# A change to a kernel

A Trainium2 kernel in Tile. Each change is traced through the code before it is run; then its result is given, and at the end why.

## The inputs

From the reference program:

~~~python
D_MODEL = 1024
BATCH = 1
SEQ = 256
DEPTH = 2
GRID_W = 64
NA_HEADS = 8
NA_HEAD_DIM = 64
NA_WIN_R = 8
NA_WIN_C = 16
NA_W = NA_HEADS * NA_HEAD_DIM
MLA_HEADS = 4
MLA_Q_RANK = 384
MLA_KV_RANK = 256
MLA_NOPE = 128
MLA_ROPE = 64
MLA_V = 128
MLA_QK = MLA_NOPE + MLA_ROPE
MLA_W = MLA_HEADS * MLA_V
GQA_HEADS = 8
GQA_KV_HEADS = 2
GQA_HEAD_DIM = 64
GQA_WINDOW = 128
GQA_Q_W = GQA_HEADS * GQA_HEAD_DIM
GQA_KV_W = GQA_KV_HEADS * GQA_HEAD_DIM
BLOCK = 128
N_BRANCH = 3
D_FF = 2816
CONV_W = 3
ROPE_THETA = 10000.0
EPS = 1e-6
NEG_INF = -1e30
IN_SPLITS = (3 * NA_W, MLA_Q_RANK, MLA_KV_RANK, MLA_ROPE, GQA_Q_W, 2 * GQA_KV_W, N_BRANCH * D_MODEL)
IN_W = 3 * NA_W + MLA_Q_RANK + MLA_KV_RANK + MLA_ROPE + GQA_Q_W + 2 * GQA_KV_W + N_BRANCH * D_MODEL
CTX_LEN = 256
HEAD_DIM = 64
ATTN_DIM = D_MODEL // 2
N_Q_HEADS = ATTN_DIM // HEAD_DIM
N_KV_HEADS = N_Q_HEADS // 4
Q_PER_KV = N_Q_HEADS // N_KV_HEADS
KV_DIM = N_KV_HEADS * HEAD_DIM
GMLP_DIM = D_MODEL - ATTN_DIM
def setup_inputs(seed=0):
    out = dict(first_inputs(seed))
    for name, value in second_inputs(seed + 1).items():
        if name != "x":
            out[name + "_2"] = value
    return out
def setup_inputs(seed=0):
    import zlib
    import numpy as np
    out = dict(_drawn_inputs(seed))
    spreads = {}
    factors = {'norm1_g': 2.704,
     'b_gate': 8.0,
     'na_rpb': 3.493,
     'mla_qa_g': 8.0,
     'mla_kva_g': 6.903,
     'gqa_sink': 8.0,
     'norm1_g_2': 4.273,
     'q_norm_g_2': 8.0,
     'k_norm_g_2': 8.0,
     'gmlp_norm_g_2': 6.998,
     'b_spatial_2': 7.148,
     'norm2_g_2': 2.85}
    for name, (base, spread) in spreads.items():
        noise = np.random.default_rng([zlib.crc32(name.encode()), seed]).standard_normal(out[name].shape)
        drawn = base * np.exp(spread * noise) if base else spread * noise
        out[name] = __import__('jax').numpy.asarray(drawn.astype(out[name].dtype))
    for name, factor in factors.items():
        out[name] = (out[name] * factor).astype(out[name].dtype)
    return out
~~~

## The kernel

This version passes the check below. Parts that the changes do not touch are left out, as marked.

~~~python
import math
from contextlib import ExitStack, nullcontext
from functools import partial
import numpy as np
import concourse.bass as bass
import concourse.tile as tile
from concourse import mybir
from concourse.masks import make_identity
F32 = mybir.dt.float32
F32R = mybir.dt.float32r
I32 = mybir.dt.int32
AF = mybir.ActivationFunctionType
ALU = mybir.AluOpType
AX = mybir.AxisListType
PSUM = bass.MemoryType.PSUM
P = 128
D = 1024
T = 256
TE = T + 2
KD = D // P
L = 2
EPS = 1e-6
NEG = -1e30
FF = 2816
KF = FF // P
EARLY = 2
NT = 6
NT2 = 4
NKF = 5
NP = 4
PACT = (False, False, False, False)
PIN = (True, True, True, True)
WV2 = (0.4, 1.0)
NMR = 2
MOFF = 200
PIPE = 1
WV = (0.35, 0.9, 0.4)
R1 = ((0.0, 1.0, 0.0, 1.0), (0.0, 1.0, 0.0, 1.0))
R2 = (1.0, 1.0, 2.0)
SWAP16 = [i ^ 16 for i in range(32)]
def program(tc, A, out, stop=None):
    nc = tc.nc
    V, S, G, PE = nc.vector, nc.scalar, nc.gpsimd, nc.tensor
    count = [0]
    def mk(pool, shape, dtype=F32, tag=None, bufs=None):
        count[0] += 1
        kw = {} if bufs is None else {"bufs": bufs}
        return pool.tile(shape, dtype, tag=tag, name=f"{tag}_{count[0]}", **kw)
    top = ExitStack()
    with top:
        cp = top.enter_context(tc.tile_pool(name="cp", bufs=1))
        up = top.enter_context(tc.tile_pool(name="up", bufs=8))
        wp = top.enter_context(tc.tile_pool(name="wp", bufs=5))
        sp = top.enter_context(tc.tile_pool(name="sp", bufs=4))
        pa = top.enter_context(tc.tile_pool(name="pa", bufs=4, space=PSUM))
        pss = top.enter_context(tc.tile_pool(name="pss", bufs=2, space=PSUM))
        pst = top.enter_context(tc.tile_pool(name="pst", bufs=1, space=PSUM))
        pso = top.enter_context(tc.tile_pool(name="pso", bufs=1, space=PSUM))
        def acc():
            return mk(pa, [P, 512], tag="acc")
        def small(shape, dtype=F32, tag="sm", bufs=4):
            return mk(sp, shape, dtype, tag=tag, bufs=bufs)
        def u8(shape, dtype=F32):
            return mk(up, shape, dtype, tag="u8")
        xx = mk(cp, [P, KD, 2 * T], tag="xx")
        def const(key, pool=cp):
            t = mk(pool, list(A[key].shape), tag="c_" + key, bufs=1)
            nc.sync.dma_start(t, A[key])
            return t
        par1 = const("par1")
        for k in range(0, KD, 2):
            nc.sync.dma_start(xx[:, k : k + 2, 0:T], A["xT"][:, k : k + 2, :])
        ident = mk(cp, [P, P], tag="ident")
        make_identity(nc, ident)
        ones = mk(cp, [P, P], tag="ones")
        V.memset(ones, 1.0)
        mhalf = mk(cp, [P, 16], tag="mhalf")
        V.memset(mhalf, -0.5)
        last_lo, pin = [None], [None]
        def load_w(ap, *cuts, by_piece=False):
            raw = mk(wp, [P, 2048], tag="raw", bufs=3)
            if not by_piece:
                nc.sync.dma_start(raw[:, : cuts[-1]], ap)
            pieces, a = [], 0
            for b in cuts:
                if by_piece:
                    nc.sync.dma_start(raw[:, a:b], ap[:, a:b])
                hi = mk(wp, [P, 1024], F32R, tag="hi")
                lo = mk(wp, [P, 1024], F32R, tag="lo")
                S.copy(hi[:, : b - a], raw[:, a:b])
                with tc.issue_after(pin[0].ins) if pin[0] is not None else nullcontext():
                    last_lo[0] = V.tensor_sub(lo[:, : b - a], raw[:, a:b], hi[:, : b - a].bitcast(F32))
                pieces.append((hi, lo))
                a = b
            tick()
            return pieces
        def mm3(ps, a, b, start, stop):
            PE.matmul(ps, a[0], b[0], start=start, stop=False)
            PE.matmul(ps, a[0], b[1], start=False, stop=False)
            return PE.matmul(ps, a[1], b[0], start=False, stop=stop)
        def at(pair, *ix):
            return pair[0][ix], pair[1][ix]
        def mm_w(ps, piece, c0, kts, x, start=True, stop=True):
            for k in range(kts):
                c = c0 + k * P
                ins = mm3(ps, at(piece, slice(None), slice(c, c + P)), x(k), start and k == 0, stop and k == kts - 1)
            return ins
        def mm_pair(pss2, pieces, x, order=range(KD), late=2):
            for part in (order[: KD - late], order[KD - late :]):
                for ps, piece in zip(pss2, pieces):
                    for k in part:
                        mm3(ps, at(piece, slice(None), slice(k * P, k * P + P)), x(k), k == order[0], k == order[-1])
        def split(src, hi, lo, scale=None):
            if scale is None:
                S.copy(hi, src)
                return V.tensor_sub(lo, src, hi.bitcast(F32))
            else:
                S.activation(hi, src, AF.Copy, scale=scale)
                return V.scalar_tensor_tensor(lo, src, scale, hi.bitcast(F32), op0=ALU.mult, op1=ALU.subtract)
        def rsqrt(src, shape, scale, eps):
            n = int(np.prod(shape[1:]))
            kw = {"bufs": 2} if n > 8 else {}
            big = "L" if n > 8 else ""
            v = small(shape, tag="rs_v" + big, **kw)
            V.tensor_scalar(v, src, scale, eps, op0=ALU.mult, op1=ALU.add)
            y = small(shape, tag="rs_y" + big, **kw)
            G.tensor_tensor(y, v, mhalf[:, :n] if len(shape)==2 else mhalf[:, :n].rearrange('p (a b) -> p a b', b=shape[2]), op=ALU.pow)
            return y
        def rows_of(col, row):
            ps = mk(pso, [P, 512], tag="o")
            for b in range(2):
                dg = mk(sp, [P, P], tag="diag", bufs=2)
                last = V.tensor_scalar_mul(dg, ident, col[:, b : b + 1])
                PE.matmul(ps[:, b * P : (b + 1) * P], ones, dg, start=True, stop=True)
            S.copy(row, ps[:, 0:T])
            return last
        def square_sum(pool, bufs, srcs, scales=None):
            total = mk(pool, [P, T], tag="nt", bufs=bufs)
            for k, src in enumerate(srcs):
                dst = total if k == 0 else mk(pool, [P, T], tag="nt", bufs=bufs)
                S.activation(dst, src, AF.Square, scale=1.0 if scales is None else scales[:, k : k + 1])
                if k:
                    V.tensor_add(total, total, dst)
            return total
        def col_sums(*totals):
            ps = mk(pso, [P, 512], tag="o")
            for i, total in enumerate(totals):
                for b in range(2):
                    o = 4 * i + 2 * b
                    PE.matmul(ps[:, o : o + 2], total[:, b * P : (b + 1) * P], ones[:, 0:2], start=True, stop=True)
            return ps[:, 0 : 4 * len(totals) : 2]
        def rms_cols(total, dim):
            return rsqrt(col_sums(total), [P, 2], 1.0 / dim, EPS)
        glob = {}
        frow = mk(cp, [P, 3, T], tag="frow")
        csil = mk(cp, [P, 2, D], tag="csil")
        mods = [[mk(cp, [P, KD, 2], tag=f"mods{l}{i}") for i in range(6)] for l in range(L)]
        for t in mods[1][2:]:
            V.memset(t, 0.0)
        def silu_rows():
            th = u8([P, 2, D])
            nc.sync.dma_start(csil, A["cvec"])
            for i in range(2):
                S.activation(th[:, i, :], csil[:, i, :], AF.Tanh, scale=0.5)
                V.tensor_scalar(th[:, i, :], th[:, i, :], 1.0, 0.5, op0=ALU.add, op1=ALU.mult)
                V.tensor_mul(csil[:, i, :], csil[:, i, :], th[:, i, :])
        def mod_tasks():
            for l in range(L):
                for m in range(48):
                    part = small([P, 2], tag="mpart", bufs=2)
                    for half in range(2):
                        w = mk(cp, [P, 512], tag="mraw", bufs=NMR)
                        nc.sync.dma_start(w, A["w_mod"][l, m, half])
                        for i in range(2 if l == 0 or m < 16 else 1):
                            junk = mk(cp, [P, 512], tag="mjunk", bufs=1)
                            V.tensor_tensor_reduce(out=junk, in0=w, in1=csil[:, i, half * 512 : half * 512 + 512],
                                                   op0=ALU.mult, op1=ALU.add, scale=1.0,
# ... lines 178 to 182 left out
        def mod_step():
            with tc.high_priority(offset=-MOFF), tc.issue_after(last_lo[0].ins):
                next(mod, None)
        def tick():
            mod_state[1] += mod_state[2]
            while mod_state[1] >= 1.0:
                mod_state[1] -= 1.0
                mod_state[0] += 1
                mod_step()
        def mod_until(n):
            while mod_state[0] < n:
                mod_state[0] += 1
                mod_step()
        def mod_rate(r):
            mod_state[2] = r
        def stream():
            return u8([P, KD, TE], F32R), u8([P, KD, TE], F32R)
        def cut(s):
            return slice(s * T, (s + 1) * T)
        def mod_rows(pool, bufs, row, a, sh, s, h):
            for k in range(KD):
                t = mk(pool, [P, T], tag="nt", bufs=bufs)
                V.scalar_tensor_tensor(t, xx[:, k, cut(s)], a[:, k, s : s + 1], row, op0=ALU.mult, op1=ALU.mult)
                hi, lo = h[0][:, k, 0:T], h[1][:, k, 0:T]
                S.activation(hi, t, AF.Identity, bias=sh[:, k, s : s + 1])
                V.scalar_tensor_tensor(lo, t, sh[:, k, s : s + 1], hi.bitcast(F32), op0=ALU.add, op1=ALU.subtract)
        def raw_shift(sh, s, e):
            b = sh[:, :, s].unsqueeze(2).to_broadcast([P, KD, TE - T])
            S.copy(e[0][:, :, T:], b)
            V.tensor_sub(e[1][:, :, T:], b, e[0][:, :, T:].bitcast(F32))
        def raw_tile(a, s, e, k):
            return split(xx[:, k, cut(s)], e[0][:, k, 0:T], e[1][:, k, 0:T], a[:, k, s : s + 1])
        def scale_of(md, g, i):
            a = mk(cp, [P, KD, 2], tag="modA", bufs=3)
            V.scalar_tensor_tensor(a, md[i], 1.0,
                                   g.unsqueeze(2).to_broadcast([P, KD, 2]), op0=ALU.add, op1=ALU.mult)
            return a
        def run(gen):
            for _ in gen:
                pass
        def chain(*gens):
            for g in gens:
                yield from g
        def weave(main, side, ratio):
            due = 0.0
            for _ in main:
                due += ratio
                while due >= 1.0:
                    next(side, None)
                    due -= 1.0
            run(side)
        def pipelined(steps):
            held = {}
            for i in range(len(steps) + PIPE):
                if i < len(steps):
                    held[i] = steps[i][0]()
                if i >= PIPE:
                    steps[i - PIPE][1](held.pop(i - PIPE))
                    yield
        def softmax_tail(p, src, bias, scale=1.0, sink=None, on_act=False):
            sm = small([P, 1], tag="sum")
            S.activation(p, src, AF.Exp, bias=bias, scale=scale, accum_out=sm)
            if sink is not None:
                e = small([P, 1], tag="esink", bufs=3)
                S.activation(e, sink, AF.Exp, bias=bias)
                s2 = small([P, 1], tag="sum2", bufs=3)
                V.tensor_add(s2, sm, e)
                sm = s2
            r = small([P, 1], tag="rsum")
            V.reciprocal(r, sm)
            if on_act:
                S.activation(p, p, AF.Copy, scale=r)
            else:
                V.tensor_scalar_mul(p, p, r)
            return p
        def transposed(pool, p, n):
            pt = mk(pool, [P, n, P], tag="ptS", bufs=4)
            ps = mk(pst, [P, 512], tag="pt")
            for k in range(n):
                PE.transpose(ps[:, k * P : (k + 1) * P], p[:, k * P : (k + 1) * P], ident)
            S.copy(pt, ps[:, : n * P].rearrange("p (k q) -> p k q", q=P))
            return pt
        def heads_out(po, pts, v, n):
            for k in range(n):
                for i in range(2):
                    PE.matmul(po[64 * i : 64 * i + 64, :], v(k, i), pts[i][:, k, :], start=k == 0, stop=k == n - 1)
        def rope(z, dst, C, Sg, pool, bufs):
            n = z.shape[-1]
            sw = mk(pool, [P, n], tag="nt", bufs=bufs)
            V.stream_shuffle(sw, z, SWAP16)
            t = mk(pool, [P, n], tag="nt", bufs=bufs)
            V.tensor_mul(t, z, C)
            V.tensor_mul(sw, sw, Sg)
            V.tensor_add(dst, t, sw)
        def block1():
            with ExitStack() as st:
                kp = st.enter_context(tc.tile_pool(name="b1", bufs=2))
                def accumulate(total, src, k, scales=None):
                    dst = total if k == 0 else mk(kp, [P, T], tag="nt", bufs=NT)
                    S.activation(dst, src, AF.Square, scale=1.0 if scales is None else scales[:, k : k + 1])
                    if k:
                        V.tensor_add(total, total, dst)
                def pair8():
                    return u8([P, KD, T], F32R), u8([P, KD, T], F32R)
                def half4():
                    t = u8([P, 2, 4, T], F32R)
                    return t[:, 0], t[:, 1]
                def norm(g):
                    e, h = pair8(), pair8()
                    total = mk(kp, [P, T], tag="nt", bufs=NT)
                    for k in range(KD):
                        x = xx[:, k, 0:T]
                        split(x, e[0][:, k, :], e[1][:, k, :], g[:, k : k + 1])
                        sq = total if k == 0 else mk(kp, [P, T], tag="nt", bufs=NT)
                        S.activation(sq, x, AF.Square)
                        if k:
                            V.tensor_add(total, total, sq)
                    row = mk(kp, [P, T], tag="row")
                    last = rows_of(rms_cols(total, D), row)
                    if PIN[0]:
                        pin[0] = last
                    for k in range(KD):
                        t = mk(kp, [P, T], tag="nt", bufs=NT)
                        V.scalar_tensor_tensor(t, xx[:, k, 0:T], g[:, k : k + 1], row, op0=ALU.mult, op1=ALU.mult)
                        split(t, h[0][:, k, :], h[1][:, k, :])
                    return e, h, row
                for l in range(L):
                    pr = par1[:, l, :]
                    n1g, n2g = pr[:, 0:8], pr[:, 8:16]
                    bgate, qag, kvag = pr[:, 16:40], pr[:, 40:43], pr[:, 43:45]
                    cw, cb, sink = pr[:, 45:177], pr[:, 177:221], pr[:, 221:229]
                    def wi(c):
                        return load_w(A["w_in"][l, c], 1024, 2048)
                    def ztile(piece, x, tag=None):
                        ps = acc()[:, :T] if tag is None else mk(pss, [P, 512], tag="s")[:, :T]
                        mm_w(ps, piece, 0, KD, lambda k: at(x, slice(None), k, slice(None)))
                        return ps
                    def zpair(w, x):
                        ps = [acc()[:, :T] for _ in range(2)]
                        mm_pair(ps, w, lambda k: at(x, slice(None), k, slice(None)))
                        return ps
                    mod_rate(R1[l][0])
                    w0 = load_w(A["w_in"][l, 0], 1024, 2048, by_piece=l == 0)
                    if l == 0:
                        ropec, gmask = const("rope", kp), const("gmask", kp)
                        C, Sg = ropec[:, 0, :], ropec[:, 1, :]
                        glob["fing"], glob["par2"] = const("fing"), const("par2")
                    hb = small([P, 24], tag="hb", bufs=2)
                    V.tensor_scalar_mul(hb, bgate, 0.5)
                    e, h, row = norm(n1g)
                    cz, mg = xx[:, 0:5, T:], xx[:, :, T:]
                    pe = mk(kp, [P, 3, T], tag="pe", bufs=1)
                    qpe, kpe = pe[:, 0:2, :], pe[:, 2, :]
                    for c in range(3):
                        w = wi(c) if c else w0
                        first = zpair(w, e) if c == 0 else None
                        for mi in range(2):
                            j = 2 * c + mi
                            if c < EARLY:
                                V.tensor_mul(cz[:, j, :], first[mi] if first else ztile(w[mi], e), row)
                            elif j < 5:
                                S.copy(cz[:, j, :], ztile(w[mi], h))
                            else:
                                rope(ztile(w[mi], h), kpe, C, Sg, kp, NT)
                    def latent_norm(lo, hi, g):
                        dst = half4()
                        lrow = mk(kp, [P, T], tag="row")
                        rows_of(rms_cols(square_sum(kp, NT, [cz[:, j, :] for j in range(lo, hi)]), P * (hi - lo)), lrow)
                        for j in range(lo, hi):
                            t = mk(kp, [P, T], tag="nt", bufs=NT)
                            V.scalar_tensor_tensor(t, cz[:, j, :], g[:, j - lo : j - lo + 1], lrow, op0=ALU.mult, op1=ALU.mult)
                            split(t, dst[0][:, j - lo, :], dst[1][:, j - lo, :])
                        return dst
                    cq = latent_norm(0, 3, qag)
                    ckv = latent_norm(3, 5, kvag)
                    def na_qk(dst, c0, scale):
                        for c in range(2):
                            w = wi(c0 + c)
                            for mi in range(2):
                                ps = ztile(w[mi], h)
                                split(ps, dst[0][:, 2 * c + mi, :], dst[1][:, 2 * c + mi, :], scale)
                            yield
                    def na_v(nav):
                        for c in range(2):
                            w = wi(7 + c)
                            for b in range(2):
                                ps = acc()[:, :T]
                                for k in range(KD):
                                    mm3(ps, at(h, slice(None), k, slice(b * P, (b + 1) * P)),
                                        at(w[k // 4], slice(None), slice(k % 4 * T, k % 4 * T + T)), k == 0, k == KD - 1)
                                S.copy(nav[:, b, c * T : (c + 1) * T], ps)
                            yield
                    def gqa_proj(gq, gk, gv):
                        for c in range(2):
                            w = wi(9 + c)
                            for mi in range(2):
                                qz = mk(kp, [P, T], tag="nt", bufs=NT)
                                S.activation(qz, ztile(w[mi], h), AF.Copy, scale=0.125)
                                rope(qz, qz, C, Sg, kp, NT)
                                split(qz, gq[0][:, 2 * c + mi, :], gq[1][:, 2 * c + mi, :])
                            yield
                        w = wi(11)
                        kz = mk(kp, [P, T], tag="nt", bufs=NT)
                        rope(ztile(w[0], h), kz, C, Sg, kp, NT)
# ... lines 387 to 402 left out
                    sc_mla = 192.0 ** -0.5
                    w = load_w(A["w_uq0"][l], 768, 1536)
                    xq = lambda k: at(cq, slice(None), k, slice(None))
                    xkv = lambda k: at(ckv, slice(None), k, slice(None))
                    for j in range(4):
                        ps = acc()[:, :T]
                        mm_w(ps, w[j // 2], j % 2 * 384, 3, xq)
                        S.activation(qn[:, j, :], ps, AF.Copy, scale=sc_mla)
                    w = load_w(A["w_uq1"][l], 768)
                    for j in range(2):
                        ps = acc()[:, :T]
# ... lines 414 to 416 left out
                        rope(qz, qpe[:, j, :], C, Sg, kp, NT)
                    w = load_w(A["w_ukv"][l], 1024, 2048)
                    for j in range(4):
                        ps = acc()[:, :T]
# ... lines 421 to 428 left out
                    def y_out(ps, y, j):
                        split(ps, y[0][:, j, :], y[1][:, j, :])
                    def mla_attn(y):
                        hold = {}
                        def front(j, b):
                            r0, bs = 64 * (j % 2), slice(b * P, (b + 1) * P)
                            ps = mk(pss, [P, 512], tag="s")[:, :T]
                            PE.matmul(ps, qn[:, j, bs], kn[:, j, :], start=True, stop=False)
                            PE.matmul(ps, qpe[r0 : r0 + 64, j // 2, bs], kpe[r0 : r0 + 64, :], start=False, stop=True)
                            nm = small([P, 1], tag="nm")
                            V.tensor_reduce(nm, ps, axis=AX.X, op=ALU.max, negate=True)
                            return softmax_tail(mk(kp, [P, T], tag="p", bufs=NP), ps, nm, on_act=PACT[1])
                        def back(p, j, b):
                            hold[b] = transposed(kp, p, 2)
                            if b == 1:
                                po = mk(pso, [P, 512], tag="o")[:, :T]
                                for c in range(2):
                                    for k in range(2):
                                        PE.matmul(po[:, c * P : (c + 1) * P], mv[:, k, j * P : (j + 1) * P], hold[c][:, k, :],
                                                  start=k == 0, stop=k == 1)
                                y_out(po, y, j)
                        return pipelined([(partial(front, j, b), partial(back, j=j, b=b)) for j in range(4) for b in range(2)])
                    def scores(q, k, rs, j, kj, b):
                        ps = mk(pss, [P, 512], tag="s")[:, :T]
                        mm3(ps, at(q, rs, j, slice(b * P, (b + 1) * P)), at(k, rs, kj, slice(None)), True, True)
                        return ps
                    def heads(front, back):
                        return pipelined([(partial(front, j, i, b), partial(back, j=j, i=i, b=b))
                                          for j in range(4) for b in range(2) for i in range(2)])
                    def head_back(y, v, hold):
                        def back(p, j, i, b):
                            if i == 0 and b == 0:
                                hold["po"] = mk(pso, [P, 512], tag="o")[:, :T]
                            hold[i] = transposed(kp, p, 2)
                            if i == 1:
                                heads_out(hold["po"][:, b * P : (b + 1) * P], hold, lambda k, i: v(k, j, i), 2)
                                if b == 1:
                                    y_out(hold["po"], y, j)
                        return back
                    def na_attn(y):
                        hold = {}
                        def front(j, i, b):
# ... lines 471 to 480 left out
                            V.tensor_scalar_mul(nm, mx, -1.0)
                            return softmax_tail(s2, s2, nm, on_act=PACT[2])
                        return heads(front, head_back(y, lambda k, j, i: nav[:, k, (2 * j + i) * 64 : (2 * j + i) * 64 + 64], hold))
                    def gqa_attn(y, gq, gk, gv):
                        def front(j, i, b):
                            hd = j + 4 * i
                            ps = scores(gq, gk, slice(64 * i, 64 * i + 64), j, 0, b)
                            s2 = mk(kp, [P, T], tag="p", bufs=NP)
                            mx = small([P, 1], tag="mx")
                            V.tensor_tensor_reduce(out=s2, in0=ps, in1=gmask[:, b, :], op0=ALU.add, op1=ALU.max,
                                                   scale=1.0, scalar=NEG, accum_out=mx)
                            nm = small([P, 1], tag="nm")
                            V.tensor_scalar(nm, mx, sink[:, hd : hd + 1], -1.0, op0=ALU.max, op1=ALU.mult)
                            return softmax_tail(s2, s2, nm, sink=sink[:, hd : hd + 1], on_act=PACT[0])
                        return heads(front, head_back(y, lambda k, j, i: gv[:, k, 64 * i : 64 * i + 64], {}))
                    def merge(br, y, mg, first):
                        xy = lambda k: at(y, slice(None), k, slice(None))
                        w = None
                        for c in range(4):
                            wg = wi(12 + 4 * br + c)
                            gt = mk(kp, [P, 2, T], tag="gt")
                            for mi in range(2):
                                j = 8 * br + 2 * c + mi
                                S.activation(gt[:, mi, :], ztile(wg[mi], h), AF.Tanh, scale=0.5, bias=hb[:, j : j + 1])
                            yield
                            if c % 2 == 0:
                                w = load_w(A["w_br"][l, br, c // 2], 1024, 2048)
                            for mi in range(2):
                                ps = acc()[:, :T]
                                mm_w(ps, w[c % 2], mi * 512, 4, xy)
                                g, m = gt[:, mi, :], mg[:, 2 * c + mi, :]
                                if first:
                                    V.scalar_tensor_tensor(m, g, 1.0, ps, op0=ALU.add, op1=ALU.mult)
                                else:
                                    V.scalar_tensor_tensor(g, g, 1.0, ps, op0=ALU.add, op1=ALU.mult)
                                    G.tensor_add(m, m, g)
                            yield
                    if l == 0:
                        silu_rows()
                    mod_rate(R1[l][1])
                    yg, naq, nak = half4(), half4(), half4()
                    weave(gqa_attn(yg, gq, gk, gv), chain(na_qk(naq, 3, 0.125), na_qk(nak, 5, 1.0), na_v(nav)), WV[0])
                    ym = half4()
                    weave(mla_attn(ym), merge(2, yg, mg, True), WV[1])
                    yn = half4()
                    weave(na_attn(yn), merge(1, ym, mg, False), WV[2])
                    run(merge(0, yn, mg, False))
                    mh = pair8()
                    for j in range(KD):
                        split(mg[:, j, :], mh[0][:, j, :], mh[1][:, j, :], 0.5)
                    for c in range(4):
                        w = load_w(A["w_out"][l, c], 1024, 2048)
                        first = zpair(w, mh) if c == 0 else None
                        for mi in range(2):
                            j = 2 * c + mi
                            V.tensor_add(xx[:, j, 0:T], xx[:, j, 0:T], first[mi] if first else ztile(w[mi], mh))
                    if stop == f"mix{l}":
                        return
                    w0 = load_w(A["w_up"][l, 0], 1024, 2048)
                    e, h, row = norm(n2g)
                    f = []
                    def conv(ps, t):
                        y = mk(kp, [P, T], tag="p", bufs=4)
                        S.activation(y, ps, AF.Identity, scale=cw[:, 44 + t : 45 + t], bias=cb[:, t : t + 1])
                        V.scalar_tensor_tensor(y[:, 1:T], ps[:, 0 : T - 1], cw[:, t : t + 1], y[:, 1:T], op0=ALU.mult, op1=ALU.add)
                        V.scalar_tensor_tensor(y[:, 0 : T - 1], ps[:, 1:T], cw[:, 88 + t : 89 + t], y[:, 0 : T - 1], op0=ALU.mult, op1=ALU.add)
                        return y
                    mod_rate(R1[l][2])
                    for j in range(KF):
                        if j % 4 == 0:
                            f.append(half4())
                        w = load_w(A["w_up"][l, j], 1024, 2048) if j else w0
                        y = []
                        first = zpair(w, e) if j == 0 else None
                        for mi in range(2):
                            ps = first[mi] if first else ztile(w[mi], e if j < EARLY else h, "s" if j % 3 == 2 else None)
                            if j < EARLY:
                                u = mk(kp, [P, T], tag="nt", bufs=NT)
                                V.tensor_mul(u, ps, row)
                                ps = u
                            y.append(conv(ps, mi * KF + j))
                        a, g = y
                        S.activation(g, g, AF.Gelu_apprx_tanh)
                        V.tensor_mul(a, a, g)
                        split(a, f[-1][0][:, j % 4, :], f[-1][1][:, j % 4, :])
                    mod_rate(R1[l][3])
                    if l == L - 1:
                        mod_until(32)
                        nc.sync.dma_start(xx[:, :, T:], A["ctxT"])
                    for m in range(KD):
                        ps = acc()[:, :T]
                        for half in range(2):
                            w = load_w(A["w_down"][l, m, half], 768, 1408)
                            for i, (k0, kn_) in enumerate(((0, 6), (6, 5))):
                                k0 += half * 11
                                glob["last_mm"] = mm_w(ps, w[i], 0, kn_, lambda k: at(f[(k0 + k) // 4], slice(None), (k0 + k) % 4, slice(None)),
                                     start=k0 == 0, stop=k0 == 17)
                        V.tensor_add(xx[:, m, 0:T], xx[:, m, 0:T], ps)
                        if l == L - 1:
                            accumulate(frow[:, 0, :], xx[:, m, 0:T], m)
                            accumulate(frow[:, 1, :], xx[:, m, 0:T], m, glob["fing"])
                            if m == 0:
                                for k in range(KD):
                                    accumulate(frow[:, 2, :], xx[:, k, T:], k)
                                rows_of(rms_cols(frow[:, 2, :], D), frow[:, 2, :])
                                a1 = scale_of(mods[0], glob["par2"][:, 0, 0:8], 1)
                                hc = stream()
                                mod_rows(kp, NT, frow[:, 2, :], a1, mods[0][0], 1, hc)
                                al = mk(cp, [P, KD, 2], tag="modA", bufs=3)
                                V.tensor_mul(al, a1, glob["fing"].unsqueeze(2).to_broadcast([P, KD, 2]))
                    if stop == f"ffn{l}":
                        return
                e = stream()
                raw_shift(mods[0][0], 0, e)
                wk = load_w(A["w_in2"][0, 2], 1024, 2048)
                for k in range(KD):
                    raw_tile(al, 0, e, k)
                glob["start"] = hc, e, al, wk
        def final_rows():
            ps = col_sums(frow[:, 0, :], frow[:, 1, :])
            v = small([P, 4], tag="fv", bufs=1)
            V.tensor_scalar_add(v[:, 0:2], ps[:, 0:2], D * EPS)
            V.scalar_tensor_tensor(v[:, 2:4], v[:, 0:2], EPS, ps[:, 2:4], op0=ALU.mult, op1=ALU.add)
            r = rsqrt(v, [P, 4], 1.0 / D, 0.0)
            last = rows_of(r[:, 2:4], frow[:, 1, :])
            if PIN[1]:
                pin[0] = last
            rows_of(r[:, 0:2], frow[:, 0, :])
        def block2():
            with ExitStack() as st:
                kp = st.enter_context(tc.tile_pool(name="b2", bufs=2, reuse_waits="tile"))
                mod_rate(R2[0])
                axial = const("axial", kp)
                sel2 = const("sel2", kp)
                LAT, CTX, BOTH = slice(0, T), slice(T, 2 * T), slice(0, 2 * T)
                def u8p():
                    return u8([P, 4, 512], F32R), u8([P, 4, 512], F32R)
                def tmp():
                    return mk(kp, [P, 512], tag="kf", bufs=NKF)
                def half(pairs, k, cols):
                    t = pairs[k // 4]
                    return t[0][:, k % 4, cols], t[1][:, k % 4, cols]
                def add_square(total, s, k):
                    dst = total if k == 0 else mk(kp, [P, T], tag="nt", bufs=NT2)
                    S.activation(dst, xx[:, k, cut(s)], AF.Square)
                    if k:
                        V.tensor_add(total, total, dst)
                def total_tile():
                    return mk(kp, [P, T], tag="tot", bufs=2)
                def mm_x(ps, piece, x, n):
                    mm_w(ps[:, 0:n], piece, 0, KD, lambda k: at(x, slice(None), k, slice(0, n)))
                def finish(ps, row, dst, func):
                    b = small([P, 1], tag="shb")
                    S.copy(b, ps[:, T : T + 1])
                    V.tensor_mul(dst, ps[:, 0:T], row)
                    S.activation(dst, dst, func, bias=b)
                lat = None
                for l in range(L):
                    last = l == L - 1
                    pr = glob["par2"][:, l, :]
                    n1g, n2g = pr[:, 0:8], pr[:, 8:16]
                    qg, kg, gng = pr[:, 16:18], pr[:, 18:20], pr[:, 68:72]
                    md = mods[l]
                    N = T if last else 2 * T
                    NB = N // P
# ... lines 646 to 652 left out
                    def tables(g):
                        tab = mk(kp, [P, 2, T], tag="tabs", bufs=1)
                        for s in range(2):
                            V.tensor_scalar_mul(tab[:, s, :], axial[:, s, :], g[:, s : s + 1])
                        return tab
                    def head_rms(z, nb):
                        n = nb * P
                        sq = tmp()
                        S.activation(sq[:, :n], z[:, :n], AF.Square)
                        po = mk(pso, [P, 512], tag="o")
                        for b in range(nb):
                            PE.matmul(po[:, 2 * b : 2 * b + 2], sq[:, b * P : (b + 1) * P], sel2, start=True, stop=True)
                        return rsqrt(po[:, 0 : 2 * nb].rearrange("p (a b) -> p a b", b=2), [P, nb, 2], 1.0 / 64, EPS)
                    def rot(z, tab, n, g):
                        rope(z[:, 0:T], z[:, 0:T], tab[:, 0, :], tab[:, 1, :], kp, NT2)
                        if n > T:
                            S.activation(z[:, T:n], z[:, T:n], AF.Copy, scale=g[:, 0:1])
# ... lines 670 to 673 left out
                    def z_lat(piece, z):
                        ps = acc()
                        mm_x(ps, piece, e, TE)
                        finish(ps, row_l, z[:, LAT], AF.Identity)
                    def z_lat2(w, zz):
                        ps = [acc(), acc()]
                        mm_pair([p[:, 0:TE] for p in ps], w, lambda k: at(e, slice(None), k, slice(0, TE)))
                        return lambda: [finish(p, row_l, z[:, LAT], AF.Identity) for p, z in zip(ps, zz)]
                    def z_ctx(piece, z):
                        ps = acc()
                        mm_x(ps, piece, hc, T)
                        S.copy(z[:, CTX], ps[:, 0:T])
                    def k_done(kf):
                        rk = head_rms(kf, 4)
                        rot(kf, tables(kg), 512, kg)
                        po = mk(pso, [P, 512], tag="o")
                        for b in range(4):
                            kb = mk(kp, [P, 2, 64], tag="kb", bufs=1)
                            V.tensor_copy(kb, rk[:, b, :].unsqueeze(2).to_broadcast([P, 2, 64]))
                            PE.matmul(po[:, b * P : (b + 1) * P], kb.rearrange("p a b -> p (a b)"), ident, start=True, stop=True)
                        V.tensor_mul(kf, kf, po)
                        split(kf, *kk)
                    def v_done(vt):
                        ps = mk(pst, [P, 512], tag="pt")
                        for b in range(4):
                            PE.transpose(ps[:, b * P : (b + 1) * P], vt[:, b * P : (b + 1) * P], ident)
                        S.copy(vv, ps.rearrange("p (k q) -> p k q", q=P))
                    def q_done(j, z):
                        V.tensor_scalar_mul(sc[:, j, 0:NB, :], head_rms(z, NB), 0.125)
                        rot(z, qtab, N, qg)
                        split(z[:, :N], q[0][:, j, full], q[1][:, j, full])
                    if l == 0:
# ... lines 706 to 712 left out
                        done = z_lat2(wk, zs)
                        wq = load_w(A["w_in2"][l, 0], 1024, 2048)
                        done()
                        for i in range(2):
# ... lines 717 to 724 left out
                    else:
# ... lines 726 to 728 left out
                        ins = rows_of(rms_cols(tot[0], D), row_l)
                        if PIN[2]:
                            pin[0] = ins
                        done = z_lat2(wk, zs)
                        wq = load_w(A["w_in2"][l, 0], 1024, 2048)
                        qtab = tables(qg)
                        done()
# ... lines 736 to 748 left out
                    if l == 0:
                        for k in range(KD):
                            V.scalar_tensor_tensor(xx[:, k, LAT], xx[:, k, LAT], glob["fing"][:, k : k + 1], frow[:, 0, :], op0=ALU.mult, op1=ALU.mult)
                    w = load_w(A["w_in2"][l, 1], 1024, 2048)
                    for mi in range(2):
                        z = tmp()
# ... lines 755 to 759 left out
                    for c in range(2):
                        w = load_w(A["w_in2"][l, 5 + c], 1024, 2048)
                        for b in range(NB):
                            ps = acc()[:, :T]
# ... lines 764 to 781 left out
                    def u_tasks():
                        for c in range(2):
                            w = load_w(A["w_in2"][l, 3 + c], 1024, 2048)
                            for mi in range(2):
                                ps = acc()
                                for s in streams:
                                    mm_x(ps[:, cut(s)], w[mi], (hl, hc)[s], T)
                                S.activation(u[:, 2 * c + mi, full], ps[:, full], AF.Gelu_apprx_tanh)
                                yield
                    gm = []
                    def mix_tasks():
                        gm[:] = u8p()
                        for g in range(4):
                            ps = acc()[:, :N]
                            for b in range(NB):
                                PE.matmul(ps[:, b * P : (b + 1) * P], vg[:, b, g * P : (g + 1) * P], wsT[:, g, :], start=True, stop=True)
                            t = tmp()
                            V.scalar_tensor_tensor(t[:, :N].rearrange("p (a b) -> p a b", b=P), ps.rearrange("p (a b) -> p a b", b=P),
# ... lines 800 to 805 left out
                    def attn():
                        hold = {}
                        def front(j, side, i, b):
                            rs, bb, nk = slice(64 * i, 64 * i + 64), 2 * side + b, (512, T)[side]
                            ps = mk(pss, [P, 512], tag="s")[:, :nk]
                            mm3(ps, at(q, rs, j, slice(bb * P, (bb + 1) * P)), at(kk, rs, slice(side * T, 512)), True, True)
                            nm = small([P, 1], tag="nm")
                            V.tensor_reduce(nm, ps, axis=AX.X, op=ALU.max, negate=True)
                            s = sc[:, j, bb, i : i + 1]
                            nm2 = small([P, 1], tag="nm2")
                            V.tensor_mul(nm2, nm, s)
                            return softmax_tail(tmp()[:, :nk], ps, nm2, scale=s, on_act=PACT[3])
                        def back(p, j, side, i, b):
                            if i == 0 and b == 0:
                                hold["po"] = mk(pso, [P, 512], tag="o")[:, :T]
                            n = (4, 2)[side]
                            hold[i] = transposed(kp, p, n)
                            if i == 1:
                                heads_out(hold["po"][:, b * P : (b + 1) * P], hold,
                                          lambda k, i: vv[:, 2 * side + k, 64 * i : 64 * i + 64], n)
                                if b == 1:
                                    split(hold["po"], ya[0][:, j, cut(side)], ya[1][:, j, cut(side)])
                        return pipelined([(partial(front, j, s, i, b), partial(back, j=j, side=s, i=i, b=b))
                                          for j in range(4) for s in streams for b in range(2) for i in range(2)])
                    def update(m, ps, i, cols):
                        for s in range(cols.start // T, cols.stop // T):
                            V.scalar_tensor_tensor(xx[:, m, cut(s)], ps[:, s * T - cols.start : s * T - cols.start + T],
                                                   md[i][:, m, s : s + 1], xx[:, m, cut(s)], op0=ALU.mult, op1=ALU.add)
                    mod_until(80)
                    def out_half(part, x, use, by_stream=False):
                        for c in range(2):
                            w = load_w(A["w_out2"][l, part, c], 1024, 2048)
                            if part == 0 and c == 1:
                                glob["w1"] = load_w(A["w_ff1"][l, 0], 1024, 2048)
                            for cols in [cut(s) for s in streams] if by_stream and c else [full]:
                                for mi in range(4):
                                    ps = acc()[:, : cols.stop - cols.start]
                                    mm_w(ps, w[mi // 2], mi % 2 * 512, 4, lambda k: at(x, slice(None), k, cols))
                                    use(4 * c + mi, ps, cols)
                                    yield
                    def gate(m, ps, cols):
                        update(m, ps, 2, cols)
# ... lines 848 to 850 left out
                    else:
                        run(u_tasks())
                    mod_rate(R2[1])
                    ya = u8p()
                    weave(attn(), fill, WV2[l])
                    def products(ap, x, cols_list, use, first=None):
                        w = ap if isinstance(ap, list) else load_w(ap, 1024, 2048)
                        for cols in cols_list:
                            if first:
# ... lines 860 to 868 left out
                    sides = [cut(s) for s in streams]
                    a2 = scale_of(md, n2g, 4)
                    es = [stream() for s in streams]
                    tot = [total_tile() for s in streams]
                    for s in streams:
                        raw_shift(sh2, s, es[s])
                    def mixed(m, ps, cols):
                        update(m, ps, 2, cols)
                        for s in range(cols.start // T, cols.stop // T):
                            raw_tile(a2, s, es[s], m)
                            add_square(tot[s], s, m)
                    run(out_half(0, ya, mixed, True))
                    rows = [frow[:, s, :] for s in streams]
                    for s in streams:
                        ins = rows_of(rms_cols(tot[s], D), rows[s])
                    if PIN[3]:
                        pin[0] = ins
                    if stop == f"att{l}":
                        return
                    mod_rate(R2[2])
                    for qq in range(4):
                        r8 = [u8p(), u8p()]
                        for c in range(4):
                            w = load_w(A["w_ff1"][l, 4 * qq + c], 1024, 2048) if qq + c else glob["w1"]
                            for s in streams:
                                first = [acc(), acc()] if qq == 0 and c == 0 else None
# ... lines 895 to 914 left out
                        def down(mi, ps, cols):
                            m = 2 * c + mi
                            update(m, ps, 5, cols)
                            if end and last:
                                nc.sync.dma_start(out[:, m, :], xx[:, m, LAT])
                            elif end:
                                for s in range(cols.start // T, cols.stop // T):
                                    if s == 0:
                                        raw_tile(al, 0, lat[0], m)
                                    add_square(tot[s], s, m)
                        for c in range(4):
                            if c == 3 and end and not last:
                                w2 = load_w(A["w_ff2"][l, qq, c], 1024, 2048)
                                wk = load_w(A["w_in2"][l + 1, 2], 1024, 2048)
                            else:
                                w2 = None
# ... lines 931 to 939 left out
def chunks(w, width):
    k, m = w.shape
    return np.ascontiguousarray(w.reshape(k // P, P, m // width, width).transpose(2, 1, 0, 3)).reshape(m // width, P, -1)
def tiles_of(w, n):
    k, m = w.shape
    t = w.reshape(k // P, P, m // (n * P), n, P).transpose(2, 1, 3, 0, 4)
    return np.ascontiguousarray(t).reshape(m // (n * P), P, -1)
def cols(v):
    return v.reshape(-1, P).T
def lay(a):
# ... lines 950 to 957 left out
    zc = np.concatenate([
# ... lines 959 to 961 left out
        np.arange(3008, 6080)])
    z = [a["w_in"][l][:, zc] for l in range(L)]
    o["w_in"] = np.stack([np.concatenate([tiles_of(w[:, :1792], 2), chunks(w[:, 1792:2304], 256), tiles_of(w[:, 2304:], 2)]) for w in z])
    qc = np.concatenate([np.arange(192 * h, 192 * h + 128) for h in range(4)])
    pc = np.concatenate([192 * h + 128 + perm for h in range(4)])
# ... lines 967 to 973 left out
    uc = np.concatenate([np.concatenate([j * P + np.arange(P), FF + j * P + np.arange(P)]) for j in range(KF)])
    o["w_up"] = np.stack([tiles_of(a["w_up"][l][:, uc], 2) for l in range(L)])
    o["w_down"] = np.stack([np.stack([chunks(a["w_down"][l][i * 1408 : (i + 1) * 1408], 128) for i in range(2)], axis=1) for l in range(L)])
    sink = lambda l: np.repeat(a["gqa_sink"][l][None, :], P, axis=0)
# ... lines 978 to 998 left out
    inv = (np.float32(10000.0) ** (-np.arange(16, dtype=f4) / f4(16))).astype(f4)
    row, col = (np.arange(T) // 64).astype(f4), (np.arange(T) % 64).astype(f4)
    ang = np.concatenate([row[:, None] * inv, row[:, None] * inv, col[:, None] * inv, col[:, None] * inv], axis=1)
    o["axial"] = np.concatenate([table(ang)] * 2, axis=0)
    i, j = np.arange(P)[:, None, None] + P * np.arange(2)[None, :, None], np.arange(T)[None, None, :]
# ... lines 1004 to 1023 left out
def build(nc, arrays, stop=None):
    A = {k: nc.dram_tensor(f"in_{k}", list(v.shape), F32, kind="ExternalInput").ap() for k, v in arrays.items()}
    out = nc.dram_tensor("out_0_dram", [P, KD, T], F32, kind="ExternalOutput").ap()
    with tile.TileContext(nc) as tc:
        program(tc, A, out, stop)
def kernel(**inputs):
    import concourse.bacc as _bacc
    from concourse.bass_utils import run_bass_kernel_spmd as _run
    arrays = lay({k: np.asarray(v) for k, v in inputs.items()})
    nc = _bacc.Bacc("TRN2", target_bir_lowering=False, num_devices=1)
    build(nc, arrays)
    r = _run(nc, [{f"in_{k}": v for k, v in arrays.items()}], core_ids=[0])
    got = np.asarray(r.results[0]["out_0_dram"])
    return np.ascontiguousarray(got.transpose(2, 1, 0).reshape(1, T, D))
~~~

## The check

Each version is built for the chip and then run in the instruction-level simulator with its race detector on. The run must end, and the outputs must be finite and agree with the reference within bounds. A version can fail by a data race, a semaphore race, a deadlock, NaN or inf, wrong values, a read of memory that it has not written, or a refusal by the build. The simulator fills memory that was never written with NaN and refuses most reads of bytes that still belong to an earlier tile. Tile gives a tile its slot at its first write; tiles of one tag take their slots in the order in which the code first writes them, while other ready work may be reordered; a deadlock over slots is found when the kernel is built. The race detector takes semaphore waits and drains, with what follows from them, as order. Queue order serves between TensorE's matmuls and transposes, except in the row-tile case below; on another engine it does not order a compute instruction's write after an earlier compute instruction's read, whatever the distance. It also counts as data races, when nothing orders them, two engines on one PSUM bank and 32-partition quadrant, reads included; two matmuls from different row tiles of one tiling mode into one bank and quadrant; and two Pool instructions in which different Q7 cores both read or both write the same 16 partitions, the cores being counted from each operand's start partition. A wait on an engine's compute instruction covers its earlier compute instructions. Most reads of SBUF or PSUM bytes last written under another tensor's name are refused, padding included.

## Change 1, to the kernel above

~~~diff
--- before.py
+++ after.py
@@ -29,14 +29,14 @@
 NKF = 5
 NP = 4
 PACT = (False, False, False, False)
-PIN = (True, True, True, True)
-WV2 = (0.4, 1.0)
+PIN = (False, True, True, False)
+WV2 = (0.39, 1.36)
 NMR = 2
 MOFF = 200
 PIPE = 1
-WV = (0.35, 0.9, 0.4)
-R1 = ((0.0, 1.0, 0.0, 1.0), (0.0, 1.0, 0.0, 1.0))
-R2 = (1.0, 1.0, 2.0)
+WV = (0.35, 1.1, 0.28)
+R1 = ((0.33, 1.05, 0.05, 1.0), (0.25, 1.0, 0.0, 0.03))
+R2 = (0.89, 2.13, 3.23)
 SWAP16 = [i ^ 16 for i in range(32)]
 def program(tc, A, out, stop=None):
     nc = tc.nc
@@ -76,6 +76,8 @@
         V.memset(ones, 1.0)
         mhalf = mk(cp, [P, 16], tag="mhalf")
         V.memset(mhalf, -0.5)
+        warm = mk(cp, [P, 16], tag="warm")
+        S.activation(warm, mhalf, AF.Square)
         last_lo, pin = [None], [None]
         def load_w(ap, *cuts, by_piece=False):
             raw = mk(wp, [P, 2048], tag="raw", bufs=3)
@@ -287,7 +289,7 @@
                 def half4():
                     t = u8([P, 2, 4, T], F32R)
                     return t[:, 0], t[:, 1]
-                def norm(g):
+                def norm(g, ap):
                     e, h = pair8(), pair8()
                     total = mk(kp, [P, T], tag="nt", bufs=NT)
                     for k in range(KD):
@@ -301,11 +303,12 @@
                     last = rows_of(rms_cols(total, D), row)
                     if PIN[0]:
                         pin[0] = last
+                    w1 = load_w(ap, 1024, 2048)
                     for k in range(KD):
                         t = mk(kp, [P, T], tag="nt", bufs=NT)
                         V.scalar_tensor_tensor(t, xx[:, k, 0:T], g[:, k : k + 1], row, op0=ALU.mult, op1=ALU.mult)
                         split(t, h[0][:, k, :], h[1][:, k, :])
-                    return e, h, row
+                    return e, h, row, w1
                 for l in range(L):
                     pr = par1[:, l, :]
                     n1g, n2g = pr[:, 0:8], pr[:, 8:16]
@@ -329,12 +332,12 @@
                         glob["fing"], glob["par2"] = const("fing"), const("par2")
                     hb = small([P, 24], tag="hb", bufs=2)
                     V.tensor_scalar_mul(hb, bgate, 0.5)
-                    e, h, row = norm(n1g)
+                    e, h, row, w1 = norm(n1g, A["w_in"][l, 1])
                     cz, mg = xx[:, 0:5, T:], xx[:, :, T:]
                     pe = mk(kp, [P, 3, T], tag="pe", bufs=1)
                     qpe, kpe = pe[:, 0:2, :], pe[:, 2, :]
                     for c in range(3):
-                        w = wi(c) if c else w0
+                        w = (w0, w1)[c] if c < 2 else wi(c)
                         first = zpair(w, e) if c == 0 else None
                         for mi in range(2):
                             j = 2 * c + mi
@@ -537,7 +540,7 @@
                     if stop == f"mix{l}":
                         return
                     w0 = load_w(A["w_up"][l, 0], 1024, 2048)
-                    e, h, row = norm(n2g)
+                    e, h, row, w1 = norm(n2g, A["w_up"][l, 1])
                     f = []
                     def conv(ps, t):
                         y = mk(kp, [P, T], tag="p", bufs=4)
@@ -549,7 +552,7 @@
                     for j in range(KF):
                         if j % 4 == 0:
                             f.append(half4())
-                        w = load_w(A["w_up"][l, j], 1024, 2048) if j else w0
+                        w = load_w(A["w_up"][l, j], 1024, 2048) if j > 1 else (w0, w1)[j]
                         y = []
                         first = zpair(w, e) if j == 0 else None
                         for mi in range(2):
~~~

### Trace

1. The hunks in order.
- `PIN` entries 0 and 3 turn False: `pin[0]` is not set in `norm`, nor after the attention rows of block 2.
- `WV2`, `WV`: weave ratios; they alter interleaving over tags `acc`, `s`, `o`, `pt`, `u8`.
- `R1`, `R2`: rates added by `tick()` at each `load_w`; they alter when `mod_step` draws from `mod`, touching `mraw`, `mjunk`, `mpart`, `csil`, `mods`.
- `warm`: new [128,16] F32 tile in `cp`, written by a ScalarE Square of `mhalf`.
- `norm(g, ap)`: a load of `w1` between the row and the `h` loop; tags `raw` (3), `hi`/`lo` (5).
- Both callers of `norm` take `w1`, and the two loops use `(w0, w1)` for their first two trips.

2. PIN. `load_w` uses `tc.issue_after(pin[0].ins) if pin[0] is not None else nullcontext()`. With `PIN[0]` False, `pin[0]` stays None through block 1; None is handled. `PIN[1]` True sets it in `final_rows`. These are NoSync order edges, and the data dependencies of `tensor_sub` on `raw` and `hi` are unaffected. Closed by the `nullcontext()` arm.

3. `warm`. ScalarE reads SBUF and writes SBUF, which is legal. `V.memset(mhalf, -0.5)` is the line before and writes all 16 columns; VectorE to ScalarE is a tracked read after write. The Square result 0.25 is finite and no one reads it. Growth is 64 bytes of data per partition. Nothing is wrong here.

4. `w1` in `norm`: can the slots cycle? `w0` holds two `hi` and two `lo`, `w1` two more of each: 4 of 5. Nothing inside `norm` allocates another. The first `hi` of `wi(2)` takes slot 5, its second needs `w0[0]`, whose readers are the earlier `zpair(w0, e)`. Those matmuls need only `e`, written before `rows_of`. For `w_up`, the four new pairs need the previous `w_out` pieces released; their matmuls are earlier in code and do not need `w1`. `raw` with 3 slots frees after the `hi` copy and `lo` subtract. No cycle of slots appears.

5. Contents of `w1`. In the first loop `w = (w0, w1)[c] if c < 2 else wi(c)`: c=0 index 0, c=1 index 1, c=2 index 2. In the second, j=0 and j=1 take `w_up` 0 and 1, j=2 loads 2, the last trip j=21 loads 21. Widths are 1024 and 2048 as before. The values match the old order.

6. Rates. The first trip of block 1 now runs `mod_rate(R1[0][0])` = 0.33 where it was 0.0. Question: does any `mod_step` come before what it reads is written? The printed body of `mod_tasks` has `V.tensor_tensor_reduce(out=junk, in0=w, in1=csil[:, i, half * 512 : half * 512 + 512]`. The tile `csil` is made by `mk(cp, [P, 2, D], tag="csil")`, which writes nothing. Its writers are in `silu_rows`: `nc.sync.dma_start(csil, A["cvec"])` and then `V.tensor_mul(csil[:, i, :], ...)`. The printed call is `if l == 0: silu_rows()`, just before `mod_rate(R1[l][1])`.

7. Count the ticks before that call, assuming the accumulator starts at 0 (its line is left out).
- `w0 = load_w(A["w_in"][0, 0])`: 0.33.
- `w1` in `norm`: 0.66.
- `wi(2)`: 0.99, under 1.0, no step.
- Next load: `w_uq0` at the latest, or a `gqa_proj` load if the omitted lines run it first: 1.32. `while mod_state[1] >= 1.0` holds, and `mod_step()` runs.

Further printed loads are `w_uq1` and `w_ukv`. Without gqa loads the total is 6 × 0.33 = 1.98, one step; if three gqa loads run first it is 9 × 0.33 = 2.97, two steps. At least one step precedes `silu_rows()` in either count.

8. What does that step do? `next(mod, None)` enters the generator with l=0, m=0: it allocates `mpart`, loads `mraw` and traces `tensor_tensor_reduce` with `csil[:, 0, 0:512]`, then `csil[:, 1, 0:512]`. The printed loop reaches the reduction before any printed yield. Does `issue_after(last_lo[0].ins)` or the priority offset -200 put it behind the DMA into `csil`? `last_lo[0]` is a `load_w` subtract, unrelated to `csil`. Dependencies follow code order, so a read traced before the write gets no edge from it; the later DMA instead becomes a write after this read and must wait for it. Low priority therefore cannot delay the read past the write. The old rate of 0.0 kept the mod count at zero until `silu_rows()` had been traced.

9. The consequence. At that read `csil` has no writer at all, and its slot would only be given at its first write. The access is to never-written memory, on any schedule. Had it run, NaN would flow into `mpart` and `mods[0][0]`, but the read itself comes earlier.

10. Other rates. `R1[1][3]` = 0.03 slows the tail, yet `mod_until(32)` precedes `scale_of(mods[0], ..., 1)`; `mod_until(80)` precedes the updates with `md[2]` and `md[5]`. Faster rates draw past the end harmlessly through `next(mod, None)`. `V.memset(t, 0.0)` for `mods[1][2:]` is traced at the top.

11. Weave ratios. `mla_attn` yields 8 times, × 1.1 = 8.8 side steps against 8 of `merge(2)`; `next(side, None)` tolerates exhaustion. NA yields 16, × 0.28 = 4.48, and `run(side)` completes the rest. The sides of block 1 whose lines are printed use `acc`, never `o`, so `hold["po"]` is not contested there. The l=0 fill of block 2 is partly left out.

12. Weighing. The `w1` prefetch, `warm` and pins close. The early draw from `mod` reads `csil` ahead of its only writers, in code order and with no edge able to repair it. The forecast is a fault for reading a tile never written, met near the start of the first layer. The remaining doubt lies in the omitted initial `mod_state` and in whether the builder itself would refuse the slotless read.

Verdict before the run: it reads memory that it has not written, or goes out of bounds (chance of passing: 5 in 100).

### Result

The version read memory that it had not written, or went out of bounds.

~~~text
RuntimeError: Attempt to read data for sbuf tensor csil_8_98 (id: 13) accessed memory that's uninitialized
~~~

## Trying a fix

Steps 6 to 9 found this fault: `csil_8_98` is the `csil` tile, read by the `mod_step` that rate 0.33 admits before `silu_rows()`. The repair must trace its writers first; moving that call beside the `par2` load keeps the new rate.

~~~diff
--- before.py
+++ after.py
@@ -331,4 +331,5 @@
                         C, Sg = ropec[:, 0, :], ropec[:, 1, :]
                         glob["fing"], glob["par2"] = const("fing"), const("par2")
+                        silu_rows()
                     hb = small([P, 24], tag="hb", bufs=2)
                     V.tensor_scalar_mul(hb, bgate, 0.5)
@@ -519,6 +520,4 @@
                                     G.tensor_add(m, m, g)
                             yield
-                    if l == 0:
-                        silu_rows()
                     mod_rate(R1[l][1])
                     yg, naq, nak = half4(), half4(), half4()
~~~

With a zero initial sum, `w0` adds 0.33 and no step is drawn before `silu_rows()`; later readers then get edges from its writers. `th` now takes a `u8` slot before the tiles of `norm` and releases it without needing them, so no slot cycle is expected. SBUF demand is unchanged. The left-out lines of `mod_tasks` and another fault hidden by the early stop remain as doubts. Chance of passing: 86 in 100.

The patched version passed the check.

The pass confirms that the reads of `csil` now follow its writers, and the output agrees within the bounds; the patched version was not run on a chip. The patch cures the fault and keeps every changed constant. It gives up the late place of `silu_rows()`: its DMA and tile `th` now come before `norm`. Setting `R1[0][0]` back to 0.0 should be another repair by the code, not run here, at the price of the early draws. The `warm`, `PIN` and `w1` hunks were not tested alone.

## Why change 1 failed

A read gets a dependency only on writes traced earlier. This rule comes from how the code is traced, and both runs agree with it: with the writers traced after the reduction the read was refused, and with them traced before it the check passed. Before the change, the zero rate protected these lines, since no task was drawn until `silu_rows()` had been traced.

A chip would be harmed too (not run): by the code, the reduction would consume leftover SBUF bytes for at least the first modulation task, `m` = 0 of layer 0, and nothing printed recomputes it.

The trace in hindsight. Steps 6 to 9 decided it, and the runs bear them out.

Step 10 closes too much with "`mod_until(80)` precedes the updates with `md[2]` and `md[5]`". The 80 tasks do not fill every entry: `mods[0][5]` and all of `mods[1]` depend on ticks or on a left-out `mod_until`. The patched version passed, so one or the other sufficed here.

Steps 7 and 8 rested on the left-out start of `mod_state` and rest of `mod_tasks`. The message settles both enough: a step did run early. It also settles step 12's doubt: the build accepted the read and the run refused it.

To carry over. When a rate constant moves background tasks earlier in the traced code, count the ticks to the first draw and check that every tile that task reads has its writer traced before it. A low scheduling priority does not repair a read traced before its write.
